# A change to a kernel

A Trainium2 kernel in raw Bass. Each change is traced through the code before it is run; then its result is given, and at the end why.

## The inputs

From the reference program:

~~~python
D_MODEL = 1024
BATCH = 1
SEQ = 256
DEPTH = 1
D_MIX = D_MODEL
HEAD_DIM = 64
G_WIDTH = D_MIX // 4
R_WIDTH = 3 * D_MIX // 8
M_WIDTH = D_MIX - G_WIDTH - R_WIDTH
G_HEADS = G_WIDTH // HEAD_DIM
R_HEADS = R_WIDTH // HEAD_DIM
M_HEADS = M_WIDTH // HEAD_DIM
CHUNK = 128
W_LORA = 64
A_LORA = 64
G_LORA = 128
CONV_K = 3
G_PROJ = 2 * G_WIDTH
R_PROJ = 3 * R_WIDTH + W_LORA + A_LORA + G_LORA
M_PROJ = 4 * M_WIDTH + 4 * M_HEADS
P_IN = G_PROJ + R_PROJ + M_PROJ
N_EXPERTS = 32
TOP_K = 4
D_FF = D_MODEL
SWIGLU_LIMIT = 7.0
SWIGLU_ALPHA = 1.702
MOE_BLOCK = 256
LN_EPS = 1e-5
RWKV_GN_EPS = 64e-5
DEEPNORM_ALPHA = (2 * DEPTH) ** 0.25
DEEPNORM_BETA = (8 * DEPTH) ** -0.25
kernel_name = 'hybrid_gmlp_rwkv7_mlstm_moe_encoder'
~~~

The reference program's inputs, by name, type and shape:

~~~text
x: float32 [1, 256, 1024]
w_in: float32 [1, 1024, 3480]
gmlp_ln_g: float32 [1, 256]
gmlp_ln_b: float32 [1, 256]
gmlp_ws: float32 [1, 4, 128, 128]
gmlp_bs: float32 [1, 4, 128]
rwkv_mu: float32 [1, 2, 1408]
rwkv_w0: float32 [1, 2, 384]
rwkv_w2: float32 [1, 2, 64, 384]
rwkv_a0: float32 [1, 2, 384]
rwkv_a2: float32 [1, 2, 64, 384]
rwkv_g2: float32 [1, 128, 384]
rwkv_k_k: float32 [1, 384]
rwkv_k_a: float32 [1, 384]
rwkv_r_k: float32 [1, 6, 64]
rwkv_ln_g: float32 [1, 384]
rwkv_ln_b: float32 [1, 384]
mlstm_conv_w: float32 [1, 3, 768]
mlstm_conv_b: float32 [1, 768]
mlstm_gate_b: float32 [1, 24]
mlstm_ln_g: float32 [1, 384]
w_out: float32 [1, 1024, 1024]
ln1_g: float32 [1, 1024]
ln1_b: float32 [1, 1024]
router_w: float32 [1, 1024, 32]
router_b: float32 [1, 32]
exp_w1: float32 [1, 32, 1024, 2048]
exp_b1: float32 [1, 32, 2048]
exp_w2: float32 [1, 32, 1024, 1024]
exp_b2: float32 [1, 32, 1024]
ln2_g: float32 [1, 1024]
ln2_b: float32 [1, 1024]
~~~

## The kernel

This version passes the check below. Parts that the changes do not touch are left out, as marked.

~~~python
import numpy as np
import concourse.bass as bass
from concourse import mybir
from contextlib import ExitStack
P = 128
D = 1024
S = 256
KD = D // P
NCH = S // P
HD = 64
RH = 6
RW = RH * HD
NP = RH // 2
GW = 256
NE = 32
# ... lines 16 to 18 left out
NBUF = 10
ROUNDS = 3
LOADS = 19
FIXED_E = 25
MAXPASS = S // SLOTS
F = 1024
# ... lines 25 to 51 left out
        before = (row < col) if d == 0 else (row > col)
# ... lines 53 to 82 left out
def encoder_kernel(nc, t, out, dbg=None):
# ... lines 84 to 89 left out
    with ctx:
        def sem(name):
            return ctx.enter_context(nc.semaphore(name))
# ... lines 93 to 96 left out
        bank = [ctx.enter_context(nc.psum_tensor(f"bank{i}", [P, 512], f32)) for i in range(8)]
        npass_i = ctx.enter_context(nc.sbuf_tensor("npass_i", [P, 1], i32))
        top = [0]
        def carve(n):
            o = top[0]
            top[0] += n
            assert top[0] <= POOLN, top[0]
            return o
        def view(o, *shape):
            n = int(np.prod(shape))
            a = pool_t[:, o:o + n]
            names = "abcd"[:len(shape)]
            if len(shape) == 1:
                return a
            return a.rearrange(f"p ({' '.join(names)}) -> p {' '.join(names)}",
                               **{k: v for k, v in zip(names[1:], shape[1:])})
# ... lines 113 to 131 left out
        x_tok = view(carve(2048), NCH, D)
# ... lines 133 to 222 left out
        kt_.append(rview(3, 1536, 2, NCH, P))
        bt_.append(rview(3, 2560, 2, NCH, P))
# ... lines 225 to 237 stand in the diff
        mlg = view(carve(NCH * NE), NCH, NE)
        mcum = view(carve(NCH * NE), NCH, NE)
# ... lines 240 to 243 left out
        assert top[0] <= o_fixed + 4 * D
        top[0] = o_fixed + 5 * D
        fixed_w1 = view(o_fixed, 2, 2 * F)
        fixed_w2 = view(o_fixed + 4 * D, 1, D)
        posm = view(carve(NCH * (NE * MAXPASS + 1)), NCH, NE * MAXPASS + 1)
        gatex = view(carve(NCH * (NE * MAXPASS + 1)), NCH, NE * MAXPASS + 1)
        small = view(carve(32), 32)
        bias = view(carve(F), F)
# ... lines 252 to 257 left out
        o_xs = carve(512)
        xs = view(o_xs, 4, P)
# ... lines 260 to 270 stand in the diff
        BUF = ((False, o_even), (True, 4), (True, 5), (True, 2), (True, 3), (False, POOLN - SLOT), (False, o_cst),
               (True, 0), (True, 1), (False, o_xT))
# ... lines 273 to 275 left out
        w1b = [buffer(b, 2, 2 * F) for b in range(NBUF)]
        w2b = [buffer(b, 4, D) for b in range(NBUF)]
        lne = buffer(5, 2, 2, D)[:, 0]
# ... lines 279 to 281 left out
        stream = [r for r in read_order if r != (FIXED_E, 0)]
        nth = {r: n for n, r in enumerate(stream)}
        assert len(stream) == NBUF * LOADS + 1
# ... lines 285 to 333 left out
        s_rw = sem("router_weights_loaded")
        s_rws = sem("router_gain_sums_ready")
# ... lines 336 to 342 stand in the diff
        s_lora = sem("lora_inputs_ready")
# ... lines 344 to 405 left out
        s_msk = sem("expert_mask_ready")
# ... lines 407 to 413 stand in the diff
        s_gts = sem("gate_selection_transposed")
# ... lines 415 to 421 left out
        s_w2 = sem("w2_piece_used")
        s_yev = sem("expert_out_evacuated")
# ... lines 424 to 426 left out
        s_fin = sem("x2_half_ready")
        s_cen = sem("last_half_centred")
        s_finp = sem("last_x2_half_ready")
        s_row = [sem(f"row_load{j}_landed") for j in range(5)]
# ... lines 431 to 436 left out
        s_gtr2 = sem("tokens_transposed")
        s_htr = sem("hidden_transposed")
        s_htev = sem("hiddenT_evacuated")
        s_hm = sem("up_half_clipped_or_gate_half_done")
# ... lines 441 to 446 left out
        s_spr = sem("ln2_rows_spread")
        s_spe = sem("ln2_second_halves_copied")
# ... lines 449 to 452 left out
        s_al = sem("scaled_identity_and_epsilon_ready")
# ... lines 454 to 456 left out
        s_ach = sem("act_step")
        s_pch = sem("pool_step")
        w_out = t["w_out"][0].rearrange("(k p) n -> p k n", p=P)
        ew1 = t["exp_w1"][0].rearrange("e (q p j) n -> e q p j n", p=P, j=2)
# ... lines 461 to 469 left out
        def _(sp):
            def load_piece(p):
                _, n, slot = PIECES[p]
                sp.dma_start(rview(slot, 0, KD * n), t["w_in_" + p]).then_inc(s_piece[p], 16)
# ... lines 474 to 476 left out
            sp.dma_start(rview(slot, 0, KD * P), t["w_in_C"][:, 0:KD * P]).then_inc(s_first, 16)
            sp.dma_start(xT[:, 4:8], x_T[:, 4:8]).then_inc(s_xT[1], 16)
            sp.dma_start(rview(slot, KD * P, KD * (n - P)), t["w_in_C"][:, KD * P:]).then_inc(s_piece["C"], 16)
# ... lines 480 to 485 left out
            sp.dma_start(x_tok, x_d).then_inc(s_late, 16)
# ... lines 487 to 494 left out
            def load(n, e, q):
                src, dst = (ew1[e][q], w1b[n % NBUF]) if q < 4 else (ew2[e][q - 4], w2b[n % NBUF])
                sp.dma_start(dst, src).then_inc(s_buf[n % NBUF], 16)
            def used(it, q):
                if q < 4:
                    sp.wait_ge(s_w1, it * 4 + q + 1)
                else:
                    sp.wait_ge(s_w2, it * 2 + q - 3)
            def weight_stream(it0, half0):
                e, q = stream[NBUF]
                sp.wait_ge(s_w1h, half0)
                sp.dma_start(w2b[0][:, 0:2], ew2[e][q - 4][:, 0:2]).then_inc(s_row[0], 16)
                used(it0, 0)
                sp.dma_start(w2b[0][:, 2:4], ew2[e][q - 4][:, 2:4]).then_inc(s_buf[0], 16)
                for n in range(NBUF + 1, NBUF + 4):
                    used(it0, n - NBUF)
                    load(n, *stream[n])
                e, q = stream[NBUF + 4]
                sp.wait_ge(s_w1h, half0 + 1)
                sp.dma_start(w1b[4][:, 0], ew1[e][q][:, 0]).then_inc(s_row[1], 16)
                used(it0, 4)
                sp.dma_start(w1b[4][:, 1], ew1[e][q][:, 1]).then_inc(s_buf[4], 16)
                first = NBUF + 5
                per, rounds = 6 * GROUP, (6 * FIXED_E - first) // (6 * GROUP)
                with sp.Fori(0, rounds) as g:
                    for j in range(5, per + 5):
                        used(it0 + g * GROUP + j // 6, j % 6)
                        load(NBUF + j, g * GROUP + (NBUF + j) // 6, (NBUF + j) % 6)
                for n in range(first + per * rounds, len(stream)):
                    e, q = stream[n - NBUF]
# ... lines 525 to 530 stand in the diff
                    if (e, q) in parts:
                        for signal, r0, r1 in parts[e, q]:
                            sp.dma_start(w2b[n % NBUF][:, r0:r1], ew2[e][q - 4][:, r0:r1]).then_inc(signal, 16)
                    else:
                        load(n, e, q)
            sp.wait_ge(s_ops, NP)
            load(0, 0, 0)
# ... lines 538 to 543 left out
            load(1, 0, 1)
            sp.wait_ge(s_arg, RH)
            load(2, 0, 2)
            sp.wait_ge(s_o, NP)
            load(3, 0, 3)
            sp.wait_ge(s_ot, NP)
            load(4, 0, 4)
            sp.wait_ge(s_grp, 7)
            sp.dma_start(lnr, ln_rows[:, 0:2]).then_inc(s_late, 16)
            for g in range(2):
                sp.dma_start(bias[NE * g:NE * g + NE], t["exp_b1"][0][:, F * g:F * g + F]).then_inc(s_bias, 16)
            for g in (2, 3):
                sp.dma_start(bias[NE * g:NE * g + NE], t["exp_b2"][0]).then_inc(s_bias, 16)
            load(5, 0, 5)
            load(6, 1, 0)
            sp.dma_start(fixed_w2, ew2[FIXED_E][1][:, 3:4]).then_inc(s_fixed, 16)
            for h in range(2):
                sp.wait_ge(s_mix, 3 + h)
# ... lines 562 to 570 stand in the diff
            sp.dma_start(fixed_w1[:, 1:2], ew1[FIXED_E][0][:, 1:2]).then_inc(s_fixed, 16)
            weight_stream(0, 1)
            npass = sp.value_load(npass_i[0:1, 0:1], min_val=1, max_val=MAXPASS)
            with sp.If(npass > 1):
                with sp.Fori(1, npass) as p:
                    sp.wait_ge(s_w2, p * (2 * NE))
                    for n in range(NBUF):
                        load(n, *stream[n])
                    weight_stream(p * NE, p * (2 * FIXED_E // GROUP) + 1)
            for n in range(4):
                if n < 3:
                    sp.wait_ge(s_fin, n + 1)
                else:
                    sp.wait_ge(s_finp, 1)
                c, cols = n // 2, slice(512 * (n % 2), 512 * (n % 2) + 512)
                sp.dma_start(out_d[:, c, cols], x_tok[:, c, cols]).then_inc(s_out, 16)
            sp.wait_ge(s_out, 16 * 4)
        @block.scalar
        def _(act):
            A = nc.scalar.activation
            roots = [0]
            achain = [2]
# ... lines 593 to 595 left out
            for dst, o in ((lora2.rearrange("p d c -> p (d c)"), 0), (g2, 2 * RW), (wsT.rearrange("p g q -> p (g q)"), 3 * RW)):
                act.dma_start(dst, t["small_weights"][:, o:o + dst.shape[1]]).then_inc(s_small, 16)
            def base_of(i):
# ... lines 599 to 602 left out
                if i < NR:
                    if i == 0:
                        act.wait_ge(s_par, 16)
                        act.wait_ge(s_own, 1)
                    m = MU_COL[kind] + (j if kind in "rkv" else 0)
                    A(base[:, i % 2], bank[i % 4][:, 0:S], ACT.Copy, scale=own[:, m:m + 1]).then_inc(s_base, 1)
                else:
                    A(base[:, i % 2], bank[i % 4][:, 0:S], ACT.Identity, bias=par("cb", j),
                      scale=par("cw", 6 + j)).then_inc(s_base, 1)
# ... lines 612 to 637 left out
            A(kk, kk, ACT.Ln).then_inc(s_ach, 1)
            act.wait_ge(s_ach, 1)
            A(kk, kk, ACT.Exp, scale=-0.5).then_inc(s_kkd, 1)
            act.wait_ge(s_vtr, 1)
            A(vtok[:, 0], bank[4][:, 0:RW], ACT.Copy)
            A(vtok[:, 1], bank[5][:, 0:RW], ACT.Copy).then_inc(s_vev, 1)
# ... lines 644 to 647 left out
            A(gate_r[:, 1], bank[7][:, 0:RW], ACT.Copy).then_inc(s_vev, 1)
            def inv_root(which):
# ... lines 650 to 652 left out
                A(v, v, ACT.Ln).then_inc(s_ach, 1)
                achain[0] += 1
                act.wait_ge(s_ach, achain[0])
                A(v, v, ACT.Exp, scale=-0.5).then_inc(s_std, 1)
            def key_scales(pt):
# ... lines 658 to 661 left out
                A(b["kka"], kT[:, pt], ACT.Copy, scale=par("ka", pt)).then_inc(s_ksc, 1)
            def decay_exps(pt):
# ... lines 664 to 668 left out
                A(b["exc"], b["exc"], ACT.Exp, scale=-KAPPA).then_inc(s_exp, 1)
            def token_values(j):
                act.wait_ge(s_proj, NT + j + 1)
                A(mv[:, j, :, 0:HD], bank[(NT + j) % 4][:, 0:RW].rearrange("p (h e) -> p h e", h=RH),
                  ACT.Copy).then_inc(s_base, 1)
            def out_gates(j):
# ... lines 675 to 677 left out
                A(gt[:, j - 2], b[:, RW:RW + 24], ACT.Copy).then_inc(s_base, 1)
# ... lines 679 to 697 left out
            A(row1[0:6], row1[0:6], ACT.Exp, scale=-1.0).then_inc(s_ach, 1)
            act.wait_ge(s_ach, 2)
# ... lines 700 to 712 left out
            def factors(h):
                act.wait_ge(s_arg, h + 1)
                A(ebuf, ebuf, ACT.Exp, scale=-1.0).then_inc(s_de, 1)
            def turned_in(pt, n, d):
                act.wait_ge(s_xn, 2 * NL * pt + 2 * n + d + 1)
                y = pview(1 + 4 * d, 0, 4, P)
                if n < NL - 1:
                    A(by_late(ym[:, d], d, n + 1), split(y, d, n + 1), ACT.Copy).then_inc(s_xup, 1)
                else:
                    A(ym[:, d], y, ACT.Copy).then_inc(s_xup, 1)
            def identities():
                for d in range(2):
                    A(ym[:, d], ident.unsqueeze(1).broadcast_to([P, 4, P]), ACT.Copy).then_inc(s_yid, 1)
            act.wait_ge(s_ops, NP - 1)
            identities()
            for pt in range(NP):
                for n in range(1, NL):
# ... lines 730 to 732 left out
                    for d in range(2):
                        act.wait_ge(s_tt, 12 * pt + 2 * n + d - 1)
                        A(tT[:, d], pview(4 * d + 2, 0, 2, P), ACT.Copy).then_inc(s_tev, 1)
                        if n == 2:
                            A(bktok[:, d], pview(4 * d + 2, 256, 2, P), ACT.Copy).then_inc(s_bkev, 1)
                    if n == 3:
                        if pt == 0:
                            act.wait_ge(s_gcol, 1)
                            A(emt, emt, ACT.Exp, scale=-1.0).then_inc(s_gcev, 1)
# ... lines 742 to 750 left out
                for step in range(2):
                    for d in range(2):
                        c = d if step == 0 else 1 - d
                        act.wait_ge(s_w, 4 * pt + 2 * step + d + 1)
                        A(wbuf[:, d, c::2], pview(4 * d, 0, 2, HD), ACT.Copy).then_inc(s_wev, 1)
                    if step == 0:
                        factors(2 * pt + 1)
                    for d in range(2):
                        c = d if step == 0 else 1 - d
                        act.wait_ge(s_u, 4 * pt + 2 * step + d + 1)
                        A(ubuf[:, d, c::2], pview(4 * d + 2, 256, 4, HD)[:, c::2], ACT.Copy).then_inc(s_uev, 1)
# ... lines 762 to 769 left out
                A(oT, pview(3, 0, NCH, P), ACT.Copy).then_inc(s_oTe, 1)
                if pt < NP - 1:
                    identities()
            for g in range(3):
                act.wait_ge(s_gT, g + 1)
                A(xT[:, 2 * g:2 * g + 2, :], pview(g, 0, 2, S), ACT.Copy).then_inc(s_gTe, 1)
# ... lines 776 to 778 left out
            A(xT[:, 6:8, :], pview(3, 0, 2, S), ACT.Copy).then_inc(s_gTe, 1)
            def wide_root(n):
                act.wait_ge(s_var2, n)
                v = mvar[:, (n - 1) % 2, 1:2]
                achain[0] += 1
                A(v, v, ACT.Ln).then_inc(s_ach, 1)
                act.wait_ge(s_ach, achain[0])
                A(v, v, ACT.Exp, scale=-0.5).then_inc(s_std2, 1)
            def turned_back(n):
                act.wait_ge(s_x1t, n + 1)
                c, q = n // 2, n % 2
                A(xT[:, 4 * q:4 * q + 4, P * c:P * c + P], pview(n, 0, 4, P), ACT.Copy).then_inc(s_x1e, 1)
# ... lines 791 to 794 left out
            for c in range(NCH):
                act.wait_ge(s_rexp_in, c + 1)
                last = A(gates[:, c], lg[:, c], ACT.Exp, bias=small[:, c:c + 1])
            last.then_inc(s_rexp, 1)
            nc.scalar.preload_act_table_set("sigmoid_and_others")
            act.wait_ge(s_moe, 1)
# ... lines 801 to 808 stand in the diff
                A(gT, bank[b][:, 0:S], ACT.Copy).then_inc(s_gtev, 1)
            def all_gates_turned(p):
                act.wait_ge(s_gpt, p + 1)
# ... lines 812 to 830 stand in the diff
                tokens(p * NE)
# ... lines 832 to 867 stand in the diff
            act.wait_ge(s_ach, achain[0])
# ... lines 869 to 875 stand in the diff
            mm = nc.tensor.matmul
            tr = nc.tensor.transpose
            loaded = []
            def piece_ready(p):
                if p not in loaded:
                    pe.wait_ge(s_piece[p], 16)
                    loaded.append(p)
# ... lines 883 to 888 left out
            def t_tile(i):
# ... lines 890 to 896 left out
                w = rview(PIECES[p][2], KD * col, KD, P)
                for k in range(KD):
                    if i == 0 and k == 4:
                        pe.wait_ge(s_xT[1], 16)
                    last = mm(bank[i % 4][:, 0:S], w[:, k], xT[:, k], start=(k == 0), stop=(k == KD - 1))
# ... lines 902 to 1166 left out
            def out_proj(c, hf, ks):
                for k in ks:
                    last = mm(bank[4 + 2 * c + hf][:, :], xT[:, k, P * c:P * c + P],
                              wout[hf][:, OUT_ORDER[k // 2][k % 2]], start=(k == 0), stop=(k == KD - 1))
                if k == KD - 1:
                    last.then_inc(s_mix, 1)
            def turn_sum(n):
                c, q = n // 2, n % 2
                for k in range(4):
                    last = tr(pview(n, 0, 4, P)[:, k], x_tok[:, c, P * (4 * q + k):P * (4 * q + k + 1)], ident)
                last.then_inc(s_x1t, 1)
            def logits(c, q):
                pe.wait_ge(s_x1e, 2 * c + q + 1)
                for k in range(4 * q, 4 * q + 4):
                    last = mm(bank[4 + c][:, 0:NE], xT[:, k, P * c:P * c + P], rwg[:, 0, k], start=(k == 0),
# ... lines 1182 to 1190 stand in the diff
            weigh(2 * NP - 1)
            scans_turned(NP - 1, 6)
# ... lines 1193 to 1204 left out
            out_proj(1, 0, range(2, KD))
# ... lines 1206 to 1215 left out
            turn_sum(2)
            out_proj(1, 1, (6, 7))
# ... lines 1218 to 1223 stand in the diff
            pe.wait_ge(s_msk, 1)
# ... lines 1225 to 1232 stand in the diff
            def gather_rows():
                for c in range(NCH):
                    for hf in range(2):
                        last = mm(bank[7][SLOTS * hf:SLOTS * hf + SLOTS, :], sel[:, c], x_tok[:, c, 512 * hf:512 * hf + 512],
                                  start=(c == 0), stop=(c == NCH - 1))
                last.then_inc(s_gath, 1)
            def gather_turn(n):
                pe.wait_ge(s_xsr, n)
                for j in range(4):
                    o = 256 * (j // 2) + j % 2
                    last = tr(pview(6, 0, 4, P)[:, j], xsr[:, o:o + 255:2], ident)
                last.then_inc(s_gtr2, 1)
            def combine(c, stop, done=None, last_to=None):
                for hf in range(2):
                    hp = slice(SLOTS * hf, SLOTS * hf + SLOTS)
                    last = mm(bank[2 * c + hf][:, :], gT[hp, P * c:P * c + P], ysb[hp, :], start=False, stop=stop,
                              skip_group_check=True)
                    if done is not None:
                        last.then_inc(done, 1)
                if last_to is not None:
                    last.then_inc(last_to, 1)
            def bias_rows(kinds, stop=False):
                for g in kinds:
                    gp = slice(NE * g, NE * g + NE)
                    for hf in range(2):
# ... lines 1258 to 1264 stand in the diff
                    for n, (g, k) in enumerate(order):
                        lhs = xs[:, k % 4, SLOTS * (k // 4):SLOTS * (k // 4) + SLOTS]
                        for hf in range(2):
                            hp = slice(SLOTS * hf, SLOTS * hf + SLOTS)
                            o = F * g + 512 * hf
                            last = mm(bank[4 + g][hp, :], lhs, row(k % 2)[:, o:o + 512], start=False,
                                      stop=(k == KD - 1), skip_group_check=(k < 2))
                        if q == 0 and n == 1 and half_used:
                            last.then_inc(s_w1h, 1)
# ... lines 1274 to 1284 stand in the diff
                              hidden[:, k % 4, SLOTS * (k // 4):SLOTS * (k // 4) + SLOTS],
                              w[:, 512 * hf:512 * hf + 512], start=(k == 0), stop=(k == KD - 1))
                return last
            def second_layer_half(h, loaded, hidden, b, half_used=False, rest=None):
# ... lines 1289 to 1295 stand in the diff
                last.then_inc(s_w2, 1)
            def gather_next(it):
                pe.wait_ge(s_sel, it + 1)
                gather_rows()
            def turn_gates(it, b):
                pe.wait_ge(s_gsel, it + 1)
                for c in range(NCH):
                    last = tr(bank[b][:, P * c:P * c + P], gsel[:, c], ident)
                last.then_inc(s_gts, 1)
# ... lines 1305 to 1309 left out
            def next_biases(it):
                pe.wait_ge(s_esel, it + 2)
                pe.wait_ge(s_hm, it * 2 + 1)
                bias_rows((0, 1)).then_inc(s_esu, 1)
# ... lines 1314 to 1323 left out
                        mm(bank[2 * c + hf][:, :], all_gT[c][gp], bias[gp, 512 * hf:512 * hf + 512], start=False, stop=False,
                           skip_group_check=True)
# ... lines 1326 to 1334 stand in the diff
                    if (e, q) == (FIXED_E, 5):
                        return lambda j: w2b[n % NBUF][:, j] if j < 3 else fixed_w2[:, 0]
                    return lambda j: (w1b if q < 4 else w2b)[n % NBUF][:, j]
# ... lines 1338 to 1348 stand in the diff
                gather_turn(it + 2)
# ... lines 1350 to 1372 stand in the diff
                    w2_row(j, xs, 5, row(j))
                pe.wait_ge(s_yev, a + 2)
                combine(0, False)
                combine(1, False, last_to=s_comb)
                pe.wait_ge(s_row[2], p * 16 + 16)
                for j in range(2, 4):
                    last = w2_row(j, xs, 5, row(j))
                last.then_inc(s_w2, 1)
                w = w2b[nth[NE - 1, 5] % NBUF]
                for i, rows in ((0, (0, 1)), (3, (2,)), (4, (3,))):
                    pe.wait_ge(s_row[i], p * 16 + 16 if i else p * 32 + 32)
                    for j in rows:
                        last = w2_row(4 + j, xs, 5, w[:, j])
                last.then_inc(s_w2, 1)
                pe.wait_ge(s_gtev, b + 1)
            residual(1)
            pe.wait_ge(s_bias, 64)
            pe.wait_ge(s_moe, 1)
# ... lines 1391 to 1399 stand in the diff
                with pe.Fori(0, FIXED_E // GROUP) as g:
                    for m in range(GROUP):
                        expert(p * NE + g * GROUP + m, pieces_of(None, m, base + g * (16 * ROUNDS), p * 32 + 16), p, m == 0)
                for e in range(FIXED_E // GROUP * GROUP, NE - 2):
                    expert(p * NE + e, pieces_of(e, e, base), p, False)
# ... lines 1405 to 1410 stand in the diff
            for half in range(2):
# ... lines 1412 to 1416 left out
                last.then_inc(s_spr, 1)
        @block.gpsimd
        def _(pool):
# ... lines 1420 to 1458 left out
            nc.gpsimd.memset(ysb, 0.0).then_inc(s_yev, 1)
            pool.wait_ge(s_pos, 1)
            rows4 = t["ln_rows"][0, 2 * D:4 * D].rearrange("(a q n) -> a q n", a=4, q=4)
# ... lines 1462 to 1471 stand in the diff
            steps = [0]
# ... lines 1473 to 1478 left out
            def norm_mean(which, a, w):
# ... lines 1480 to 1482 left out
                link(V.tensor_tensor(a, a, spread(mean, w), ALU.subtract))
# ... lines 1484 to 1498 left out
            link(V.scalar_tensor_tensor(own, m0, -1.0, m1, ALU.mult, ALU.subtract))
            V.tensor_scalar(own, own, 1.0, None, ALU.add).then_inc(s_own, 1)
            def shifted(i):
# ... lines 1502 to 1504 left out
                if i < NR:
                    m = MU_COL[kind] + (j if kind in "rkv" else 0)
                    prev, nxt = par("mu0", m), par("mu1", m)
                    dst = {"r": rT, "k": kT, "v": vT}[kind][:, j] if kind in "rkv" else {"wa": wa, "gd": gd}[kind]
                else:
                    prev, nxt = par("cw", j), par("cw", 12 + j)
                    dst = qk[:, j]
                link(V.scalar_tensor_tensor(b[:, 1:S], src[:, 0:S - 1], prev, b[:, 1:S], ALU.mult, ALU.add))
                V.scalar_tensor_tensor(dst[:, 0:S - 1], src[:, 1:S], nxt, b[:, 0:S - 1], ALU.mult, ALU.add)
                V.tensor_copy(dst[:, S - 1:S], b[:, S - 1:S]).then_inc(s_shift, 1)
# ... lines 1515 to 1542 left out
            def prep_relative(pt):
# ... lines 1544 to 1550 left out
                V.tensor_tensor(prep_[pt]["exc"], srel, sigw[pt], ALU.subtract).then_inc(s_rel, 1)
# ... lines 1552 to 1773 left out
            V.tensor_scalar(al_id, ident, ALPHA, None, ALU.mult).then_inc(s_al, 1)
            V.memset(small[:, 20:21], LN_EPS).then_inc(s_al, 1)
# ... lines 1776 to 1789 left out
            def centred(c):
                link(V.bn_aggr(mvar[:, c], bns[:, c].rearrange("p a b -> p (a b)")))
                V.tensor_scalar(mvar[:, c, 1:2], mvar[:, c, 1:2], LN_EPS, None, ALU.add).then_inc(s_var2, 1)
# ... lines 1793 to 1801 left out
            def choose(c):
                dve.wait_ge(s_lg, c + 1)
                link(V.scalar_tensor_tensor(lg[:, c], rrow[:, 0], mvar[:, c, 0:1], bank[4 + c][:, 0:NE], ALU.mult, ALU.add))
                link(V.scalar_tensor_tensor(lg[:, c], lg[:, c], mvar[:, c, 1:2], rrow[:, 1], ALU.mult, ALU.add))
# ... lines 1806 to 1808 left out
                V.tensor_tensor(msk[:, c], mlg[:, c], lg[:, c], ALU.not_equal).then_inc(s_msk, 1)
                V.tensor_scalar(small[:, c:c + 1], mx[:, c, 0:1], -1.0, None, ALU.mult).then_inc(s_rexp_in, 1)
# ... lines 1811 to 1830 left out
            dve.wait_ge(s_msk, NCH)
            link(V.tensor_reduce(small[:, 12:13], bank[4][:, 0:NE], X, ALU.max))
# ... lines 1833 to 1839 stand in the diff
                last = V.tensor_scalar(posm[:, :, NE * i:NE * i + NE], mcum, -1.0 - SLOTS * i, None, ALU.add)
                if i == 0:
                    link(last)
# ... lines 1843 to 1848 stand in the diff
            link(V.reciprocal(small[:, 8:10], small[:, 8:10]))
            link(V.tensor_tensor(gates, gates, spread(small[:, 8:10], NE), ALU.mult))
# ... lines 1851 to 1856 left out
            npass = dve.value_load(npass_i[0:1, 0:1], min_val=1, max_val=MAXPASS)
            with dve.Fori(0, npass) as p:
                with dve.Fori(0, NE) as e:
# ... lines 1860 to 1875 left out
                    V.tensor_scalar(ur, bank[5][:, :], 7.0, -7.0, ALU.min, ALU.max).then_inc(s_hm, 1)
                    dve.wait_ge(s_hs, it + 1)
# ... lines 1878 to 1883 stand in the diff
                last = V.bn_stats(bns[:, c, hf], bank[n][:, :])
                if hf:
                    link(last)
                    V.bn_aggr(mvar[:, c], bns[:, c].rearrange("p a b -> p (a b)")).then_inc(s_var2, 1)
            def centred_half(n):
# ... lines 1889 to 1896 stand in the diff
                c, cols = n // 2, slice(512 * (n % 2), 512 * (n % 2) + 512)
                dve.wait_ge(s_dch, centred_at)
                dve.wait_ge(s_std2, NCH + c + 1)
                dve.wait_ge(s_spr, 2)
                V.scalar_tensor_tensor(x_tok[:, c, cols], x_tok[:, c, cols], mvar[:, c, 1:2], bank[6 + n % 2][:, :], ALU.mult,
                                       ALU.add).then_inc(s_fin, 1)
# ... lines 1903 to 1909 left out
def kernel(**inputs):
# ... lines 1911 to 1924 left out
    laid("x_T", given("x")[0].T.reshape(KD, P, S).transpose(1, 0, 2).reshape(P, KD * S))
# ... lines 1926 to 1933 left out
    cols = [given(n).reshape(-1, P).T for n in ("rwkv_mu", "rwkv_w0", "rwkv_a0", "rwkv_k_k", "rwkv_k_a", "rwkv_r_k",
# ... lines 1935 to 1954 left out
~~~

## The check

Each version is built for the chip and then run in the instruction-level simulator with its race detector on. The run must end, and the outputs must be finite and agree with the reference within bounds. A version can fail by a data race, a semaphore race, a deadlock, NaN or inf, wrong values, a read of memory that it has not written, or a refusal by the build. The simulator fills memory that was never written with NaN and refuses most reads of bytes that still belong to an earlier tile. The race detector takes semaphore waits and drains, with what follows from them, as order. Queue order serves between TensorE's matmuls and transposes, except in the row-tile case below; on another engine it does not order a compute instruction's write after an earlier compute instruction's read, whatever the distance. It also counts as data races, when nothing orders them, two engines on one PSUM bank and 32-partition quadrant, reads included; two matmuls from different row tiles of one tiling mode into one bank and quadrant; and two Pool instructions in which different Q7 cores both read or both write the same 16 partitions, the cores being counted from each operand's start partition. A wait on an engine's compute instruction covers its earlier compute instructions. Most reads of SBUF or PSUM bytes last written under another tensor's name are refused, padding included.

## Change 1, to the kernel above

~~~diff
--- before.py
+++ after.py
@@ -225,13 +225,14 @@
         wout = [rview(h, 0, KD, 512) for h in range(2)]
         top[0] = o_even + SLOT
         assert o_cst == o_xT + SLOT
+        LN_GAP = 2 * F - (2 * KD * NE + KD * NE + NE + 2 * KD + 2 * NE + D)
         rw = view(carve(KD * NE), KD, NE)
         rb = view(carve(NE), NE)
         lncol = view(carve(2 * KD), 2, KD)
         rwg = view(carve(2 * KD * NE), 2, KD, NE)
         rsum = view(carve(2 * NE), 2, NE)
+        lnr = view(carve(2 * (D + LN_GAP)), 2, D + LN_GAP)[:, :, 0:D]
         rrow = view(carve(2 * NE), 2, NE)
-        lnr = view(carve(2 * D), 2, D)
         lg = view(carve(NCH * NE), NCH, NE)
         mx = view(carve(NCH * 8), NCH, 8)
         mr = view(carve(NCH * 8), NCH, 8)
@@ -260,11 +261,9 @@
         ur = view(o_xs, 512)
         gT = view(carve(S), S)
         hr = view(carve(512), 512)
-        o_xsr = carve(512)
-        xsr, hT_last = view(o_xsr, 512), view(o_xsr, 4, P)
-        o_sg = carve(512)
-        sg = ysb = view(o_sg, 512)
-        hT = view(o_sg, 4, P)
+        sg = xsr = view(carve(512), 512)
+        o_hT = carve(512)
+        hT, ysb = view(o_hT, 4, P), view(o_hT, 512)
         bns = view(carve(2 * NCH * 6), NCH, 2, 6)
         mvar = view(carve(4), NCH, 2)
         assert top[0] + SLOT <= POOLN
@@ -336,7 +335,7 @@
         s_rwb = sem("router_rows_summed")
         s_rwr = sem("router_rows_read")
         s_y = sem("residual_sum_ready")
-        s_own = sem("own_weights_ready")
+        s_own = sem("own_weights_or_last_out_half_ready")
         s_proj = sem("proj_tile_done")
         s_base = sem("proj_tile_read_by_act")
         s_shift = sem("proj_tile_shifted")
@@ -407,7 +406,7 @@
         s_pos = sem("positions_done")
         s_moe = sem("routing_ready")
         s_buf = [sem(f"buffer{b}_loaded") for b in range(NBUF)]
-        s_fixed = sem("fixed_rows_loaded")
+        s_fixed = sem("fixed_and_split_rows_loaded")
         s_sel = sem("selection_ready")
         s_gath = sem("tokens_gathered")
         s_xs = sem("tokens_evacuated")
@@ -525,6 +524,7 @@
                     used(it0 + e, q)
                     e, q = stream[n]
                     parts = {(FIXED_E, 5): ((s_buf[n % NBUF], 0, 3),),
+                             (NE - 2, 4): ((s_buf[n % NBUF], 0, 2), (s_fixed, 2, 4)),
                              (NE - 2, 5): ((s_buf[n % NBUF], 0, 2), (s_row[1], 2, 4)),
                              (NE - 1, 4): ((s_buf[n % NBUF], 0, 2), (s_row[2], 2, 4)),
                              (NE - 1, 5): ((s_row[0], 0, 2), (s_row[3], 2, 3), (s_row[4], 3, 4))}
@@ -562,9 +562,11 @@
                 load(7 + h, 1, 1 + h)
             sp.wait_ge(s_x1e, 2 * NCH)
             sp.wait_ge(s_lg, NCH)
+            sp.dma_start(w1b[9][:, 0], ew1[1][3][:, 0]).then_inc(s_fixed, 16)
+            sp.wait_ge(s_msk, NCH)
+            sp.dma_start(fixed_w1[:, 0:1], ew1[FIXED_E][0][:, 0:1]).then_inc(s_fixed, 16)
             sp.wait_ge(s_x1, NCH)
-            load(9, 1, 3)
-            sp.dma_start(fixed_w1[:, 0:1], ew1[FIXED_E][0][:, 0:1]).then_inc(s_fixed, 16)
+            sp.dma_start(w1b[9][:, 1], ew1[1][3][:, 1]).then_inc(s_buf[9], 16)
             sp.wait_ge(s_rexp, 1)
             sp.wait_ge(s_moe, 2)
             sp.wait_ge(s_gath, 1)
@@ -801,8 +803,10 @@
             def gate_sigmoid(it):
                 act.wait_ge(s_hg, it + 1)
                 A(sg, hr, ACT.Sigmoid, scale=1.702).then_inc(s_hs, 1)
-            def token_rows(it):
+            def token_rows(it, older=None):
                 act.wait_ge(s_gath, it + 1)
+                if older is not None:
+                    act.wait_ge(s_hm, older * 2 + 2)
                 A(xsr, bank[7][:, :], ACT.Copy).then_inc(s_xsr, 1)
             def gate_turned(it, b):
                 act.wait_ge(s_gts, it + 1)
@@ -812,19 +816,17 @@
                 for c in range(NCH):
                     last = A(all_gT[c][2 * NE:], bank[7][2 * NE:, P * c:P * c + P], ACT.Copy, scale=small[2 * NE:, 13:14])
                 last.then_inc(s_gpe, 1)
-            def hidden_turned(it, dst, b, read=None):
+            def hidden_turned(it, dst, b):
                 act.wait_ge(s_htr, it + 1)
-                if read is not None:
-                    act.wait_ge(s_gtr2, read + 1)
                 A(dst, pview(b, 0, 4, P), ACT.Copy).then_inc(s_htev, 1)
             def tokens(it, after=None):
                 act.wait_ge(s_gtr2, it + 1)
                 if after is not None:
                     act.wait_ge(s_ht, after + 1)
                 A(xs, pview(6, 0, 4, P), ACT.Copy).then_inc(s_xs, 1)
-            def expert_out(it, b):
+            def expert_out(it, b, n=512):
                 act.wait_ge(s_w2, it * 2 + 2)
-                A(ysb, bank[b][:, :], ACT.Copy).then_inc(s_yev, 1)
+                A(ysb[:, 0:n], bank[b][:, 0:n], ACT.Copy).then_inc(s_yev, 1)
             npass = act.value_load(npass_i[0:1, 0:1], min_val=1, max_val=MAXPASS)
             with act.Fori(0, npass) as p:
                 token_rows(p * NE)
@@ -832,36 +834,38 @@
                 all_gates_turned(p)
                 with act.Fori(0, NE - 2) as e:
                     it = p * NE + e
+                    gate_sigmoid(it)
+                    token_rows(it + 1, it)
                     gate_turned(it, 6)
-                    gate_sigmoid(it)
-                    token_rows(it + 1)
                     hidden_turned(it, hT, 7)
                     tokens(it + 1, it)
                     expert_out(it, 7)
                 a, b = p * NE + (NE - 2), p * NE + (NE - 1)
+                gate_sigmoid(a)
+                token_rows(b, a)
                 gate_turned(a, 6)
-                gate_sigmoid(a)
-                token_rows(b)
-                hidden_turned(a, hT_last, 7, b)
+                hidden_turned(a, hT, 7)
                 tokens(b, a)
                 gate_sigmoid(b)
                 hidden_turned(b, xs, 4)
                 expert_out(a, 7)
                 act.wait_ge(s_comb, p + 1)
                 gate_turned(b, 6)
-                expert_out(b, 5)
+                expert_out(b, 5, 256)
             nc.scalar.preload_act_table_set("natural_log_exp_and_others")
             act.wait_ge(s_al, 2)
-            act.wait_ge(s_spr, 1)
             for c in range(NCH):
-                A(lne[:, 0, 512 * c:512 * c + 512], bank[4 + c][:, :], ACT.Copy).then_inc(s_spe, 1)
                 act.wait_ge(s_var2, NCH + c + 1)
                 v = mvar[:, c, 1:2]
-                A(small[:, 22 + c:23 + c], mvar[:, c, 0:1], ACT.Copy, scale=-1.0).then_inc(s_ach, 1)
+                if c:
+                    A(small[:, 23:24], mvar[:, c, 0:1], ACT.Copy, scale=-1.0).then_inc(s_ach, 1)
                 A(v, v, ACT.Ln, bias=small[:, 20:21]).then_inc(s_ach, 1)
-                achain[0] += 2
+                achain[0] += 1 + c
                 act.wait_ge(s_ach, achain[0])
                 A(v, v, ACT.Exp, scale=-0.5).then_inc(s_std2, 1)
+                if c == 0:
+                    act.wait_ge(s_spr, 1)
+                    A(lne[:, 0, 512:1024], bank[5][:, :], ACT.Copy).then_inc(s_spe, 1)
             act.wait_ge(s_std2, 2 * NCH)
             achain[0] += 1
             A(small[:, 23:24], small[:, 23:24], ACT.Copy, scale=mvar[:, 1, 1:2]).then_inc(s_ach, 1)
@@ -869,7 +873,6 @@
             A(x_tok[:, 1, 512:1024], bank[3][:, :], ACT.Identity, bias=small[:, 23:24],
               scale=mvar[:, 1, 1:2]).then_inc(s_cen, 1)
             act.wait_ge(s_spr, 2)
-            act.wait_ge(s_fin, 2)
             A(lne[:, 1, 512:1024], bank[7][:, :], ACT.Copy).then_inc(s_spe, 1)
         @block.tensor
         def _(pe):
@@ -1182,9 +1185,9 @@
                               stop=(k == KD - 1))
                 if q:
                     last.then_inc(s_lg, 1)
-            def residual(c):
+            def residual(c, halves=range(2)):
                 pe.wait_ge(s_x1, c + 1)
-                for hf in range(2):
+                for hf in halves:
                     mm(bank[2 * c + hf][:, :], al_id, x_tok[:, c, 512 * hf:512 * hf + 512], start=True, stop=False,
                        skip_group_check=True)
             pe.wait_ge(s_wout, 32)
@@ -1218,6 +1221,8 @@
             logits(1, 0)
             pe.wait_ge(s_y, 4)
             turn_sum(3)
+            pe.wait_ge(s_al, 1)
+            residual(0, (0,))
             logits(1, 1)
             place, base_of_c1 = (bank[6][:, NE * i:NE * i + NE] for i in range(2))
             total = bank[4][:, 0:NE]
@@ -1225,8 +1230,7 @@
             mm(place, tri0, msk[:, 0], start=True, stop=True)
             mm(base_of_c1, ones, msk[:, 0], start=True, stop=False)
             mm(total, ones, msk[:, 0], start=True, stop=False)
-            pe.wait_ge(s_al, 1)
-            residual(0)
+            residual(0, (1,))
             pe.wait_ge(s_msk, 2)
             mm(base_of_c1, tri0, msk[:, 1], start=False, stop=True)
             mm(total, ones, msk[:, 1], start=False, stop=True).then_inc(s_pos, 1)
@@ -1258,7 +1262,7 @@
                         last = mm(bank[4 + g][SLOTS * hf:SLOTS * hf + SLOTS, :], esel[gp],
                                   bias[gp, 512 * hf:512 * hf + 512], start=True, stop=stop)
                 return last
-            def first_layer(loaded, with_combine, half_used=False):
+            def first_layer(loaded, half_used=False, gates_of=None):
                 for q in range(4):
                     row = loaded(q)
                     order = [(g, k) for k in (0, 1) for g in range(2)] if q == 0 else [(g, 2 * q + i) for g in range(2) for i in range(2)]
@@ -1274,11 +1278,12 @@
                         if q == 3 and n == 1:
                             last.then_inc(s_gsum, 1)
                     last.then_inc(s_w1, 1)
-                    if q == 1 and with_combine is not None:
-                        pe.wait_ge(s_yev, with_combine + 1)
-                        for c in range(NCH):
-                            combine(c, False)
-                        turn_gates(with_combine, 6)
+                    if q == 1 and gates_of is not None:
+                        turn_gates(gates_of, 6)
+            def combine_older(it):
+                pe.wait_ge(s_yev, it + 1)
+                for c in range(NCH):
+                    combine(c, False)
             def w2_row(k, hidden, b, w):
                 for hf in range(2):
                     last = mm(bank[b][SLOTS * hf:SLOTS * hf + SLOTS, :],
@@ -1289,7 +1294,7 @@
                 row = loaded(4 + h)
                 for j in range(4):
                     if j == 2 and rest is not None:
-                        pe.wait_ge(s_row[1], rest)
+                        pe.wait_ge(*rest)
                     last = w2_row(4 * h + j, hidden, b, row(j))
                     if j == 1 and half_used:
                         last.then_inc(s_w1h, 1)
@@ -1326,9 +1331,11 @@
             def pieces_of(e, m, base, lead=None):
                 def loaded(q):
                     if (e, q) == (FIXED_E, 0):
-                        pe.wait_ge(s_fixed, 48)
+                        pe.wait_ge(s_fixed, 64)
                         return lambda j: fixed_w1[:, j]
                     n = nth[m, q]
+                    if n == 9:
+                        pe.wait_ge(s_fixed, 64)
                     if lead is not None and n in (NBUF, NBUF + 4):
                         pe.wait_ge(s_row[n // 4 % 2], lead)
                     pe.wait_ge(s_buf[n % NBUF], base + (16 * (n // NBUF) + 16))
@@ -1338,11 +1345,12 @@
                 return loaded
             def expert(it, loaded, p, half_used):
                 pe.wait_ge(s_xs, it + 1)
-                first_layer(loaded, it, half_used)
+                first_layer(loaded, half_used)
+                combine_older(it)
                 if half_used:
                     pe.wait_ge(s_gpe, p + 1)
                 gather_next(it + 1)
-                next_biases(it)
+                turn_gates(it, 6)
                 pe.wait_ge(s_xsr, it + 2)
                 turn_hidden(it, 7)
                 pe.wait_ge(s_gtev, it + 1)
@@ -1350,23 +1358,25 @@
                 pe.wait_ge(s_htev, it + 1)
                 second_layer_half(0, loaded, hT, 7, half_used)
                 second_layer_half(1, loaded, hT, 7)
+                next_biases(it)
             def last_two(a, b, base, p):
                 of_a, of_b = (pieces_of(e, e, base) for e in (NE - 2, NE - 1))
                 pe.wait_ge(s_xs, a + 1)
-                first_layer(of_a, a)
+                first_layer(of_a)
+                combine_older(a)
                 gather_next(a + 1)
-                next_biases(a)
+                turn_gates(a, 6)
                 pe.wait_ge(s_xsr, a + 2)
                 turn_hidden(a, 7)
                 pe.wait_ge(s_gtev, a + 1)
                 gather_turn(a + 2)
+                next_biases(a)
                 pe.wait_ge(s_xs, b + 1)
-                first_layer(of_b, None)
+                first_layer(of_b, gates_of=b)
                 pe.wait_ge(s_htev, a + 1)
-                second_layer_half(0, of_a, hT_last, 7)
+                second_layer_half(0, of_a, hT, 7, rest=(s_fixed, p * 16 + 80))
                 turn_hidden(b, 4)
-                turn_gates(b, 6)
-                second_layer_half(1, of_a, hT_last, 7, rest=p * 32 + 32)
+                second_layer_half(1, of_a, hT, 7, rest=(s_row[1], p * 32 + 32))
                 pe.wait_ge(s_htev, b + 1)
                 row = of_b(4)
                 for j in range(2):
@@ -1391,9 +1401,10 @@
             npass = pe.value_load(npass_i[0:1, 0:1], min_val=1, max_val=MAXPASS)
             with pe.Fori(0, npass) as p:
                 base = p * (16 * LOADS)
+                pe.wait_ge(s_yev, p * NE + 1)
+                pe.wait_ge(s_own, p + 1)
                 gather_next(p * NE)
                 pe.wait_ge(s_esel, p * NE + 1)
-                pe.wait_ge(s_yev, p * NE + 1)
                 bias_rows((0, 1)).then_inc(s_esu, 1)
                 gather_turn(p * NE + 1)
                 turn_all_gates()
@@ -1405,6 +1416,7 @@
                 all_out_biases()
                 last_two(p * NE + (NE - 2), p * NE + (NE - 1), base, p)
             pe.wait_ge(s_yev, npass * NE + 1)
+            pe.wait_ge(s_own, npass + 1)
             for c in range(NCH):
                 combine(c, True, s_all)
             pe.wait_ge(s_late2, 64)
@@ -1462,10 +1474,10 @@
             for i in range(4):
                 pool.dma_start(lnraw[32 * i:32 * i + 4], rows4[i]).then_inc(s_late2, 16)
             xe = x_tok[:, 1, 512:1024]
-            pool.wait_ge(s_spe, 2)
+            pool.wait_ge(s_spe, 1)
             pool.wait_ge(s_cen, 1)
             step(nc.gpsimd.tensor_tensor(xe, xe, lne[:, 0, 512:1024], ALU.mult))
-            pool.wait_ge(s_spe, 3)
+            pool.wait_ge(s_spe, 2)
             nc.gpsimd.tensor_tensor(xe, xe, lne[:, 1, 512:1024], ALU.add).then_inc(s_finp, 1)
         @block.vector
         def _(dve):
@@ -1833,7 +1845,6 @@
             link(V.tensor_scalar(small[:, 16:16 + MAXPASS], iota[:, 0:SLOTS:SLOTS // MAXPASS], float(MAXPASS),
                                  small[:, 12:13], ALU.mult, ALU.is_lt))
             link(V.tensor_reduce(small[:, 12:13], small[:, 16:16 + MAXPASS], X, ALU.add))
-            V.reciprocal(small[:, 13:14], small[:, 12:13])
             V.tensor_scalar(npass_i[:, :], small[:, 12:13], 0.0, None, ALU.add).then_inc(s_moe, 1)
             link(V.scalar_tensor_tensor(mcum, pview(6, 0, NCH, NE), 1.0, msk, ALU.add, ALU.mult))
             for i in range(MAXPASS):
@@ -1843,6 +1854,7 @@
                     for c in range(NCH):
                         last = V.tensor_scalar(sel[:, c], iota[:, 0:SLOTS], posm[:, c, 0:1], None, ALU.is_equal)
                     last.then_inc(s_sel, 1)
+            V.reciprocal(small[:, 13:14], small[:, 12:13])
             dve.wait_ge(s_rexp, 1)
             link(V.tensor_tensor(gates, gates, msk, ALU.mult))
             link(V.tensor_reduce(small[:, 8:10], gates, X, ALU.add))
@@ -1878,6 +1890,8 @@
                     V.tensor_tensor(hr, hr, sg, ALU.mult).then_inc(s_hm, 1)
                     dve.wait_ge(s_hm, it * 2 + 2)
                     V.scalar_tensor_tensor(hr, ur, 1.0, hr, ALU.add, ALU.mult).then_inc(s_ht, 1)
+                dve.wait_ge(s_w2, p * (2 * NE) + 2 * NE)
+                V.tensor_copy(ysb[:, 256:512], bank[5][:, 256:512]).then_inc(s_own, 1)
             halves = [(c, hf) for c in range(NCH) for hf in range(2)]
             for n, (c, hf) in enumerate(halves):
                 dve.wait_ge(s_all, n + 1)
@@ -1889,8 +1903,8 @@
                 c, cols = n // 2, slice(512 * (n % 2), 512 * (n % 2) + 512)
                 dve.wait_ge(s_var2, NCH + c + 1)
                 steps[0] += 1
-                dve.wait_ge(s_spe, 1 + n % 2)
-                V.scalar_tensor_tensor(x_tok[:, c, cols], bank[n][:, :], mvar[:, c, 0:1], lne[:, 0, cols], ALU.subtract,
+                dve.wait_ge(s_spr, 1)
+                V.scalar_tensor_tensor(x_tok[:, c, cols], bank[n][:, :], mvar[:, c, 0:1], bank[4 + n % 2][:, :], ALU.subtract,
                                        ALU.mult).then_inc(s_dch, 1)
                 return steps[0]
             def scaled_half(n, centred_at):
~~~

### Trace

1. The diff, hunk by hunk.
 - Views: `lnr` becomes two rows at pitch D + LN_GAP and moves ahead of `rrow`.
 - Scratch: `sg`/`xsr` share 512 columns; `hT`/`ysb` share 512; `hT_last` goes.
 - `s_own` and `s_fixed` are renamed and gain increments.
 - SP: piece (NE-2, 4) is split over `s_buf` and `s_fixed`; buffer 9 and `fixed_w1` row 0 are loaded in a new order.
 - ACT: `token_rows` gains a wait on `s_hm`; the loop is reordered; `expert_out` takes a width; the tail changes its `lne` copies and loses `act.wait_ge(s_fin, 2)`.
 - PE: `residual(0)` is split; combine, gate turn and biases move; new `s_own` and `s_fixed` waits.
 - Pool: the `s_spe` thresholds drop by one.
 - DVE: the reciprocal moves; a new copy from bank 5 to `ysb`; `centred_half` reads `bank[4 + n % 2]`.

2. Does the `lnr` layout match `fixed_w1`? LN_GAP = 2048 - (512 + 256 + 32 + 16 + 64 + 1024) = 144. Offsets are rw 0, rb 256, lncol 288, rwg 304, rsum 816, lnr row 0 at 880 to 1904, row 1 at 2048, and rrow at 3216. Row 0 of `fixed_w1` therefore covers everything up to lnr row 0 if the area starts at `o_fixed`. The printed carves end at 3504; the rest before the `o_fixed + 4 * D` assert is left out.

3. Is the early load of `fixed_w1` row 0 safe? It waits for `s_msk` 2, while the readers of `lnr[:, 0]` are in lines left out. Nothing printed decides it. The first half of buffer 9 is 2048 wide, the size of xT (8 × 256). Its writers are covered by `s_x1e` 4 and its PE readers by `s_lg` 2.

4. Do the `s_fixed` counts agree? Four loads (fixed_w2, buffer 9 row 0, fixed_w1 rows 0 and 1) give 64, and both PE waits ask for 64. Piece (30, 4) adds 16 per pass, so p = 0 gives 80 and p = 1 gives 96, matching `p * 16 + 80`. That DMA follows `used` waits on experts past the first 64 wait. The count holds.

5. Can `residual(0, (0,))` before `logits(1, 1)` deadlock? It needs `s_x1` 1 and `s_al` 1 before PE gives `s_lg` 2. The `s_al` writes precede the choose definitions on DVE. The incrementer of `s_x1` is left out, so no cycle can be shown.

6. Does sharing `sg` with `xsr` break? For it = 0, `gate_sigmoid(0)` writes sg after ACT's `tokens(0)` waited for `s_gtr2` 1, the reader of xsr. `token_rows(1, 0)` waits for `s_hm` 2, which follows the DVE product reading sg. A middle trip it = 10 waits for 22, the second increment of expert 10. In the last pair, `gate_sigmoid(b)` follows `tokens(b, a)` and thus `s_gtr2` b+1. Closed.

7. Does sharing `hT` with `ysb` break? `combine_older(it)` reads ysb before `turn_hidden(it, 7)` on PE, and ACT writes hT only after `s_htr` it+1. `expert_out` overwrites hT after `s_w2` 2·it+2, when both halves have read it. For a = 30, `hT` is read by both halves before `expert_out(a, 7)`. gT is rewritten after `s_gts`, issued behind the combine. Ordered as well.

8. Do the moved biases break banks or order? `next_biases(it)` still waits for `s_hm` 2·it+1 before writing banks 4 and 5, and it lies before the next `s_xs` wait. Bank 6 for `turn_gates(it, 6)` was read by `tokens`, covered by `s_xs` it+1. Bank 7 for the next gather is behind `s_yev`. In the last pair, `turn_gates(b, 6)` sits behind `s_xs` b+1. Nothing is lost here.

9. Is the split evacuation ordered? ACT now runs `expert_out(b, 5, 256)`: `act.wait_ge(s_w2, it * 2 + 2)`, then reads `bank[5][:, 0:256]`. With b = 31 the threshold is 64. DVE runs `dve.wait_ge(s_w2, p * (2 * NE) + 2 * NE)`, also 64 for p = 0, then reads `bank[5][:, 256:512]` over all 128 partitions. The SBUF halves are disjoint and both engines may read PSUM, so operands are legal. The bank and all four quadrants are the same.

10. Does anything order those two reads? ACT's other waits nearby are `s_comb` p+1 and, inside `gate_turned(b, 6)`, `s_gts` b+1; both come from PE. DVE increments `s_own` after its copy, but only PE waits for that. ACT increments `s_yev` after its copy, and DVE waits on no such value before its copy. Neither engine waits on the other between the shared release at 64 and its read. The Trainium skill's "PSUM — Partial Sum Buffer" page says ScalarE-read against VectorE-read in one bank and quadrant raises the collision even at disjoint columns. The stated check counts this too. This is a data race in pass 0, whatever npass is.

11. Is `s_own` itself sound? DVE gives 1 at the start, then 2 after pass 0. PE waits for 1 at p = 0 and for npass + 1 before the final combine. The counts agree, so DVE's ysb half is complete before use; ACT's half is covered by PE's `s_yev` waits.

12. Does the tail hold the same kind of conflict? ACT copies `bank[5]` after `s_spr` 1 and its first root. DVE `centred_half(1)` waits for `s_var2` NCH+1 and `s_spr` 1, then reads `bank[4 + 1]`, bank 5. It waits on nothing from ACT there; the replaced operand `lne[:, 0, cols]` used to keep DVE on SBUF. The call order is left out, so an intervening `scaled_half` could matter to this pair only.

13. And bank 7? ACT's `A(lne[:, 1, 512:1024], bank[7][:, :], ...)` lost `act.wait_ge(s_fin, 2)`. `scaled_half(1)` on DVE reads bank 7 and signals `s_fin`. ACT now holds only `s_spr` 2 and its own chain, so it no longer waits for that read. A second collision of the same kind.

14. Weighing: the shared scratch, the load counts and the `s_own` counts close. Hidden lines leave small room for a build assert or a deadlock at `s_x1`. The unordered ACT and DVE reads of bank 5 after `s_w2` 64 are fully printed and lie on every schedule, and come before the tail pairs. The forecast is a data race through a PSUM bank conflict.

Verdict before the run: it fails with a data race (chance of passing: 5 in 100).

### Result

The version was refused by the build.

~~~text
AssertionError: scalar_tensor_tensor: in0 and in1 cannot both be in PSUM; an instruction reads at most one non-scalar input from PSUM (copy one to SBUF first)
  line 1966, in kernel: encoder_kernel(nc, t, out, dbg)
  line 1482, in encoder_kernel: @block.vector
  line 1917, in _: at = [centred_half(n) for n in range(2)]
  line 1907, in centred_half: V.scalar_tensor_tensor(x_tok[:, c, cols], bank[n][:, :], mvar[:, c, 0:1], bank[4 + n % 2][:, :], ALU.subtract,
~~~

## Trying a fix

The build refuses `scalar_tensor_tensor` in `centred_half`, called with n = 0 and 1: in0 is `bank[n]` and in1 is now `bank[4 + n % 2]`, both in PSUM, where one non-scalar input is allowed. The change put that bank in place of `lne[:, 0, cols]` and dropped ACT's copy of bank 4. A repair must supply one input from SBUF; the gain row is fitting, because one copy serves several halves and Pool needs its second half anyway. ACT therefore copies banks 4 and 5, after the first root as the change intended, and the `s_spe` thresholds follow. No other printed instruction takes two PSUM inputs. The refusal hid the collisions of steps 10 and 13, mended here by waits on `s_yev` and `s_fin`; step 12's pair disappears.

~~~diff
--- before.py
+++ after.py
@@ -866,5 +866,6 @@
                 if c == 0:
                     act.wait_ge(s_spr, 1)
-                    A(lne[:, 0, 512:1024], bank[5][:, :], ACT.Copy).then_inc(s_spe, 1)
+                    for hf in range(2):
+                        A(lne[:, 0, 512 * hf:512 * hf + 512], bank[4 + hf][:, :], ACT.Copy).then_inc(s_spe, 1)
             act.wait_ge(s_std2, 2 * NCH)
             achain[0] += 1
@@ -874,4 +875,5 @@
               scale=mvar[:, 1, 1:2]).then_inc(s_cen, 1)
             act.wait_ge(s_spr, 2)
+            act.wait_ge(s_fin, 2)
             A(lne[:, 1, 512:1024], bank[7][:, :], ACT.Copy).then_inc(s_spe, 1)
         @block.tensor
@@ -1475,8 +1477,8 @@
                 pool.dma_start(lnraw[32 * i:32 * i + 4], rows4[i]).then_inc(s_late2, 16)
             xe = x_tok[:, 1, 512:1024]
-            pool.wait_ge(s_spe, 1)
+            pool.wait_ge(s_spe, 2)
             pool.wait_ge(s_cen, 1)
             step(nc.gpsimd.tensor_tensor(xe, xe, lne[:, 0, 512:1024], ALU.mult))
-            pool.wait_ge(s_spe, 2)
+            pool.wait_ge(s_spe, 3)
             nc.gpsimd.tensor_tensor(xe, xe, lne[:, 1, 512:1024], ALU.add).then_inc(s_finp, 1)
         @block.vector
@@ -1891,5 +1893,5 @@
                     dve.wait_ge(s_hm, it * 2 + 2)
                     V.scalar_tensor_tensor(hr, ur, 1.0, hr, ALU.add, ALU.mult).then_inc(s_ht, 1)
-                dve.wait_ge(s_w2, p * (2 * NE) + 2 * NE)
+                dve.wait_ge(s_yev, p * NE + (NE + 1))
                 V.tensor_copy(ysb[:, 256:512], bank[5][:, 256:512]).then_inc(s_own, 1)
             halves = [(c, hf) for c in range(NCH) for hf in range(2)]
@@ -1904,6 +1906,6 @@
                 dve.wait_ge(s_var2, NCH + c + 1)
                 steps[0] += 1
-                dve.wait_ge(s_spr, 1)
-                V.scalar_tensor_tensor(x_tok[:, c, cols], bank[n][:, :], mvar[:, c, 0:1], bank[4 + n % 2][:, :], ALU.subtract,
+                dve.wait_ge(s_spe, 1 + n % 2)
+                V.scalar_tensor_tensor(x_tok[:, c, cols], bank[n][:, :], mvar[:, c, 0:1], lne[:, 0, cols], ALU.subtract,
                                        ALU.mult).then_inc(s_dch, 1)
                 return steps[0]
~~~

The centred halves take one PSUM input again. `s_spe` counts 1 and 2 for the gain halves and 3 for the second row, as DVE and Pool now wait. With `s_yev` at 33 in pass 0, ACT has finished with bank 5 before DVE reads it, and `s_fin` 2 frees bank 7. Likely risks rest on left-out lines: `s_x1` before `logits(1, 1)`, and readers of `lnr` row 0 after `s_msk` 2. Passing is more likely than not. Chance of passing: 73 in 100.

The patched version passed the check.

The run confirms that all the hunks together pass the check; no hunk was run alone, and nothing was run on a chip. Steps 10 and 13's collisions, which the try calls hidden, were read from the code; no run showed them. The patch cures the fault for the check. It gives up DVE's direct PSUM read of the gain row and the overlap of the two bank 5 copies.

## Why change 1 failed

The deciding rule is the builder's, and the Trainium skill's "PSUM — Partial Sum Buffer" page states the same limit for VectorE: at most one tensor input from PSUM, pointer scalars such as `mvar[:, c, 0:1]` not counted. Every value of `n` breaks it in the changed line. Before the change `lne[:, 0, cols]`, an SBUF view, kept the instruction legal, and the `s_spe` wait ordered its read after ACT's copy.

On a chip. The build refuses this version, so no program exists and nothing reaches a chip.

The trace in hindsight. Step 12 missed the refusal. It read `centred_half(1)` as taking bank 5 and asked only which engine might touch that bank at the same time. The same instruction also names `bank[n][:, :]`, and its operand legality was assumed. Step 9 did check operands, but only for the two copies out of bank 5. Writing down both memories in step 12 would have shown PSUM and PSUM, and a build refusal comes before any race can be met, so step 14 ranked the wrong fault first.

The pairs of steps 10, 12 and 13 were not run in the failing version. As printed they are unordered ScalarE and VectorE reads of banks 5, 5 and 7. The message's line `at = [centred_half(n) for n in range(2)]` calls `centred_half(1)` straight after `centred_half(0)`, so no `scaled_half` comes between them; the call of `scaled_half(1)` stands in left-out lines. In the patched version the DVE copy into `ysb[:, 256:512]` waits for ACT's through `s_yev`, `centred_half` reads `lne`, and `act.wait_ge(s_fin, 2)` is back.

Step 7 is also loose on `gT`. For expert b the gates are turned before the combine of a, and it is `act.wait_ge(s_comb, p + 1)` that protects the rewrite. Step 8 is loose on bank 7 for the first expert of a pass: its last reader there is `all_gates_turned`, which `pe.wait_ge(s_gpe, p + 1)` covers and `s_yev` does not.

To carry over. When a change puts a tensor input of a VectorE instruction in PSUM, list the memory of every non-scalar input first: at most one may be in PSUM. Do this before tracing semaphores.
